# A change to a kernel

A Trainium2 kernel in raw Bass. Each change is traced through the code before it is run; then its result is given, and at the end why.

## The inputs

From the reference program:

~~~python
D_MODEL = 1024
BATCH = 1
SEQ = 512
DEPTH = 2
DEC_BATCH = 8
DEC_SEQ = 1
PAST_LEN = 2048
PAGE_SIZE = 128
N_MIXERS = 2
NSA_HEADS = 16
NSA_KV_HEADS = 4
HEAD_DIM = 64
NSA_GROUP = NSA_HEADS // NSA_KV_HEADS
NSA_Q = NSA_HEADS * HEAD_DIM
NSA_KV = NSA_KV_HEADS * HEAD_DIM
NSA_IN = NSA_Q + 6 * NSA_KV + 3 * NSA_HEADS
BLOCK = 64
TOP_BLOCKS = 16
N_LOCAL_BLOCKS = 2
WINDOW = 512
QUERY_BLOCK = 16
FORCE_SCORE = 1e4
HGRN_HEADS = 8
HGRN_DK = D_MODEL // HGRN_HEADS
HGRN_DV = D_MODEL // HGRN_HEADS
HGRN_CHUNK = 64
N_BUCKETS = 32
MAX_DISTANCE = 1024
D_FF = ((8 * D_MODEL + 3 * 256 - 1) // (3 * 256)) * 256
N_NSA = (DEPTH + 1) // 2
N_HGRN = DEPTH // 2
kernel_name = "nsa_hgrn2_hybrid_step"
_drawn_inputs = setup_inputs
def setup_inputs(seed: int = 0) -> dict:
    key = jax.random.key(seed)
    ks = jax.random.split(key, 24)
    n_pages = PAST_LEN // PAGE_SIZE
    n_used = DEC_BATCH * n_pages
    pool = n_used + (n_used + 3) // 4
    win_buf = min(WINDOW, PAST_LEN)
    nrm = jax.random.normal
    f32 = jnp.float32
    page_table = jax.random.permutation(ks[0], pool)[:n_used].reshape(DEC_BATCH, n_pages).astype(jnp.int32)
    return {
        "x_prompt": nrm(ks[1], (BATCH, SEQ, D_MODEL), f32),
        "x_sample": nrm(ks[2], (DEC_BATCH, DEC_SEQ, D_MODEL), f32),
        "cache_cmp_kv": nrm(ks[3], (N_NSA, pool, PAGE_SIZE, 2, NSA_KV_HEADS, HEAD_DIM), f32),
        "cache_slc_kv": nrm(ks[4], (N_NSA, pool, PAGE_SIZE, 2, NSA_KV_HEADS, HEAD_DIM), f32),
        "state_win_kv": nrm(ks[5], (N_NSA, DEC_BATCH, win_buf, 2, NSA_KV_HEADS, HEAD_DIM), f32),
        "state_hgrn": 0.5 * nrm(ks[6], (N_HGRN, DEC_BATCH, HGRN_HEADS, HGRN_DK, HGRN_DV), f32),
        "page_table": page_table,
        "norm_w": 1.0 + 0.05 * nrm(ks[7], (DEPTH, 4, D_MODEL), f32),
        "nsa_w_in": nrm(ks[8], (N_NSA, D_MODEL, NSA_IN), f32) * D_MODEL ** -0.5,
        "nsa_w_out": nrm(ks[9], (N_NSA, NSA_Q, D_MODEL), f32) * NSA_Q ** -0.5,
        "nsa_cmp_pe": 0.1 * nrm(ks[10], (N_NSA, 2, BLOCK, HEAD_DIM), f32),
        "nsa_cmp_w1": nrm(ks[11], (N_NSA, 2, BLOCK * HEAD_DIM, HEAD_DIM), f32) * (BLOCK * HEAD_DIM) ** -0.5,
        "nsa_cmp_w2": nrm(ks[12], (N_NSA, 2, HEAD_DIM, HEAD_DIM), f32) * HEAD_DIM ** -0.5,
        "rel_bias": 0.5 * nrm(ks[13], (N_BUCKETS, NSA_HEADS), f32),
        "hgrn_w_in": nrm(ks[14], (N_HGRN, D_MODEL, 4 * D_MODEL), f32) * D_MODEL ** -0.5,
        "hgrn_w_out": nrm(ks[15], (N_HGRN, D_MODEL, D_MODEL), f32) * D_MODEL ** -0.5,
        "hgrn_norm_w": 1.0 + 0.05 * nrm(ks[16], (N_HGRN, HGRN_DV), f32),
        "hgrn_lb_logits": nrm(ks[17], (DEPTH, HGRN_HEADS * HGRN_DK), f32),
        "ffn_w_gu": nrm(ks[18], (DEPTH, D_MODEL, 2 * D_FF), f32) * D_MODEL ** -0.5,
        "ffn_w_down": nrm(ks[19], (DEPTH, D_FF, D_MODEL), f32) * D_FF ** -0.5,
    }
def setup_inputs(seed=0):
    import zlib
    import numpy as np
    out = dict(_drawn_inputs(seed))
    spreads = {}
    factors = {}
    for name, (base, spread) in spreads.items():
        noise = np.random.default_rng([zlib.crc32(name.encode()), seed]).standard_normal(out[name].shape)
        drawn = base * np.exp(spread * noise) if base else spread * noise
        out[name] = __import__('jax').numpy.asarray(drawn.astype(out[name].dtype))
    for name, factor in factors.items():
        out[name] = (out[name] * factor).astype(out[name].dtype)
    return out
~~~

## The kernel

This version passes the check below. Parts that the changes do not touch are left out, as marked.

~~~python
import math
from contextlib import ExitStack
import numpy as np
import concourse.bass as bass
from concourse import mybir
F32 = mybir.dt.float32
F32R = mybir.dt.float32r
I32 = mybir.dt.int32
ALU = mybir.AluOpType
ACT = mybir.ActivationFunctionType
AX = mybir.AxisListType.X
P = 128
# ... lines 13 to 33 left out
HH = 8
# ... lines 35 to 40 left out
RING = 4
# ... lines 42 to 55 left out
    def wait(self, n=None):
# ... lines 57 to 60 left out
class Core:
    def __init__(self, nc, ctx):
# ... lines 63 to 69 left out
        self.ident = sb("ident", [P, P])
        self.ones = sb("ones", [P, P])
# ... lines 72 to 76 left out
        self.psum_free = [sem(f"unit_evacuated{s}") for s in range(RING)]
        self.loads = [0] * RING
        self.done = [0] * RING
        self.freed = [1] * RING
# ... lines 81 to 86 left out
def load_pages(eng, c, dst, src, first, count, loaded):
# ... lines 88 to 91 left out
    if count < 8:
        for x in range(count):
            one(x)
    else:
        with eng.Fori(0, count // 4) as i:
# ... lines 97 to 104 left out
def linear(c, name, w, n_units, subs, kcs, src, evac, nxt, scale=None, beside=None, norm=None, early=None, late=None, work=None, unrolled=False, first=None, start=0, opening=None, behind=None):
    nc = c.nc
    tiles = n_units * subs
    loops, rest = tiles // RING, tiles % RING
    per = 2 if work is not None else RING // subs
    base_load, base_done, base_free = list(c.loads), list(c.done), list(c.freed)
    cut_here = not isinstance(src, tuple)
    with ExitStack() as ctx:
        ps = first.ps if first is not None else \
            [ctx.enter_context(nc.psum_tensor(f"{name}_ps{j}", [P, 2, 512], F32)) for j in range(per)]
        if work is not None:
            work.use_banks(ps[2:4])
        wh, wl = first.ws if first is not None else \
            [ctx.enter_context(nc.sbuf_tensor(f"{name}_w_{n}", [P, 2, kcs * P], F32R)) for n in ("hi", "lo")]
# ... lines 119 to 125 left out
        if norm is not None:
            summed, inverse, rooted, scaled, squared, added, own_done = [nc.alloc_semaphore(f"{name}_{n}") for n in
# ... lines 128 to 157 left out
        def rounds_beside(eng, cut):
            hook = {nc.scalar: work.scalar, nc.vector: work.vector, nc.gpsimd: work.gpsimd}[eng]
            for n in range(tiles + 2):
                if n == 0:
                    continue
                if cut is not None and start < n < tiles:
# ... lines 164 to 175 left out
                if n <= tiles:
                    work.evac(eng, ps, (n - 1) % per, (n - 1) // per, tile_used)
            hook(eng, tiles + 2)
        def tile_used(eng, j, i):
            n = i * per + j
# ... lines 181 to 190 left out
        def _(sp):
# ... lines 192 to 198 left out
            if work is not None:
                for n in range(RING, tiles):
# ... lines 201 to 229 left out
        def _(act):
# ... lines 231 to 264 left out
        def _(dve):
# ... lines 266 to 325 left out
        def _(pool):
# ... lines 327 to 337 left out
        def _(pe):
            def one(s, i, opening=False):
                j, sub = s // subs, s % subs
                if work is not None:
                    n = i * RING + s
                    j = n % per
                    pe.wait_ge(c.psum_free[j], n // per + base_free[j])
                elif sub == 0:
                    pe.wait_ge(c.psum_free[j], i + base_free[j])
# ... lines 347 to 355 left out
                                             stop=(sub == subs - 1 and k == kcs - 1 and part == 2))
                    if work is not None and k == 3:
                        work.tensor(pe, 2 * n)
                last.then_inc(c.tile_done[s], 1)
                if work is not None:
                    work.tensor(pe, 2 * n + 1)
            def token_sums(bank, squares, start, stop):
                for h in range(2):
                    mm = pe.matmul(bank[:, h, 0:TH], c.ones[:, :], squares[:, h * TH:(h + 1) * TH], start=start, stop=stop)
                return mm
            if post is not None:
                token_sums(ps[3], ssq, True, True).then_inc(summed, 1)
            if first is not None:
                first.tensor(pe)
            if opening is not None:
                opening.tensor(pe, ps[RING - 1])
            if start == 0:
                one(0, 0, opening=True)
            for s in range(max(start, 1), RING):
                if s == 2 and norm is not None:
                    pe.wait_ge(added, kcs - 1)
                    pe.wait_ge(opening.ones_made, 1)
                    pe.wait_ge(c.psum_free[RING - 1], 1)
                    token_sums(ps[RING - 1], c.rstd, True, True).then_inc(summed, 1)
                if s == RING - 1 and norm is not None:
                    pe.wait_ge(own_done, 1)
                one(s, 0)
            if work is not None:
                for n in range(RING, tiles):
                    one(n % RING, n // RING)
                work.spread_out(pe)
            elif loops > 1:
                for i in repeat(pe, 1, loops, unrolled):
                    for s in range(RING):
                        one(s, i)
            for s in range(rest):
                one(s, loops)
    for s in range(RING):
        c.done[s] += loops + (s < rest)
        c.loads[s] += loops - 1 + (s < rest) + (nxt is not None)
        if s < per:
            c.freed[s] += loops + (s < rest // subs) if work is None else tiles // per
def evac_nsa(c, HT):
    def evac(eng, ps, j, i, ready):
        if eng is not c.nc.vector or j is None:
            return
        n = i * RING + j
        ready(eng, j, i)
        eng.tensor_tensor(pairs((c.XW[:, n, :] if n < KC else HT[:, n - KC, :])), ps[j][:, :, 0:TH], pairs(c.rstd[:, :]),
                          ALU.mult).then_inc(c.psum_free[j], 1)
    return evac
def evac_swiglu(c, Hh, Hl, a_t, g_t, sems):
    a_act, made, used = sems
    base_free = list(c.freed)
    def evac(eng, ps, j, i, ready):
        if j is None:
            if eng is c.nc.gpsimd:
                for m in range(2):
                    eng.sem_inc(used[m], 1)
            return
        m, is_g = j // 2, j % 2
        if eng is c.nc.vector:
            ready(eng, j, i)
            eng.wait_ge(used[m], i + 1)
            eng.tensor_tensor(pairs((g_t if is_g else a_t)[:, m, :]), ps[j][:, :, 0:TH], pairs(c.rstd[:, :]),
                              ALU.mult).then_inc(c.psum_free[j], 1)
        if eng is c.nc.scalar and not is_g:
            eng.wait_ge(c.psum_free[j], i + (base_free[j] + 1))
            eng.activation(a_t[:, m, :], a_t[:, m, :], ACT.Silu).then_inc(a_act[m], 1)
        if eng is c.nc.gpsimd and is_g:
# ... lines 426 to 428 left out
            eng.wait_ge(c.psum_free[j], i + (base_free[j] + 1))
# ... lines 430 to 438 left out
class Crossing:
    def __init__(self, c, name, Y, post_w, scale, xs, bank, sq, ssq, by_pool):
        sem = lambda n: c.nc.alloc_semaphore(f"{name}_{n}")
        self.c, self.Y, self.post_w, self.scale, self.xs = c, Y, post_w, scale, xs
        self.bank, self.sq, self.ssq, self.by_pool = bank, sq, ssq, by_pool
# ... lines 444 to 453 left out
    def sums(self, pe, h, x):
        pe.wait_ge(self.added, x + 1)
        pe.matmul(self.bank[:, h, 0:TH], self.c.ones[:, :], self.ssq[:, COLS[h]], start=True, stop=True)\
          .then_inc(self.summed, 1)
    def mean(self, dve, own, h):
        r = self.c.rstd[:, COLS[h]]
        own.link(dve.tensor_scalar(r, self.bank[:, h, 0:TH], 1.0 / D_MODEL, EPS, ALU.mult, ALU.add))
# ... lines 461 to 504 left out
    def gathered(self, pe):
        pe.wait_ge(self.x_added, KC)
        pe.wait_ge(self.inverse, 1)
        pe.matmul(self.bank[:, 0, 0:TH], self.c.ones[:, :], self.ssq[:, COLS[0]], start=True, stop=True)\
          .then_inc(self.pre_summed, 1)
    def add_squares(self, pe, h, k, buffers):
        n = h * KC + k
        pe.wait_ge(self.x_squared, n + 1)
        pe.matmul(self.bank[:, h, 0:TH], self.c.ones[:, :], self.sq[:, n % buffers, :], start=k == 0, stop=k == KC - 1)\
          .then_inc(self.x_added, 1)
class Layer:
# ... lines 516 to 518 left out
    def __init__(self, c, name, w, nxt, post_w, scale, hidden, xs, ws, sq, ssq, ps, x_ready=None, out=None):
        nc = c.nc
        sem = lambda n: nc.alloc_semaphore(f"{name}_{n}")
        self.c, self.w, self.nxt, self.hidden, self.xs, self.ps, self.sq, self.x_ready, self.out_y = \
            c, w, nxt, hidden, xs, ps, sq, x_ready, out
        self.ws = ws
        self.loads, self.done, self.freed = list(c.loads), list(c.done), list(c.freed)
# ... lines 526 to 542 left out
        for j in range(RING):
            c.freed[j] += 2
            c.done[j] += 2
        self.evac = evac_swiglu(c, hidden[0], hidden[1], a_t, g_t, (self.silu, sem("hidden_made"), self.used_h))
        for j in range(RING):
            c.done[j] += self.ROUNDS + self.DOWN // RING
            c.loads[j] += 1 + self.ROUNDS + self.DOWN // RING + (nxt is not None)
            c.freed[j] += self.ROUNDS + 2
# ... lines 551 to 560 left out
        evac, ready, ps, done = self.evac, self.ready, self.ps, self.done
# ... lines 562 to 606 left out
    def scalar(self, act):
        c, ps, Y, mid, end = self.c, self.ps, self.c.XW, self.mid, self.end
# ... lines 609 to 615 left out
        def out(n, half=None):
# ... lines 617 to 626 left out
            act.activation(y, src, ACT.Copy).then_inc(self.half_out if first else c.psum_free[j], 1)
        def down_out(u, half=None):
# ... lines 629 to 634 left out
            act.activation(y, src, ACT.Copy).then_inc(self.down_half_out if first else c.psum_free[j], 1)
# ... lines 636 to 644 left out
        act.activation(c.scrap[:, :], c.ones[:, 0:1], ACT.Sqrt)
# ... lines 646 to 678 left out
        for n in range(self.DOWN + 2):
# ... lines 680 to 684 left out
            if n == 2:
                act.wait_ge(self.used_h[0], self.ROUNDS + 1)
                act.wait_ge(self.used_h[1], self.ROUNDS + 1)
                act.activation(c.scrap[:, :], c.ones[:, 0:1], ACT.Sqrt)
# ... lines 689 to 713 left out
    def vector(self, dve):
# ... lines 715 to 759 left out
        for j in range(RING):
            dve.wait_ge(c.psum_free[j], self.freed[j] + 2)
# ... lines 762 to 768 left out
        own.link(dve.tensor_scalar(pairs(c.rstd[:, :]), mid.bank[:, :, 0:TH], 1.0 / D_MODEL, EPS, ALU.mult, ALU.add))
# ... lines 770 to 773 left out
        for n in range(self.DOWN + 2):
# ... lines 775 to 783 left out
            if n == 18:
                dve.wait_ge(end.rooted, 1)
                dve.wait_ge(self.down_half_out, RING)
                for j in range(RING):
                    dve.wait_ge(c.psum_free[j], self.freed[j] + self.base_down + 1)
# ... lines 789 to 800 left out
        for j in range(RING):
            dve.wait_ge(c.psum_free[j], self.freed[j] + self.base_down + 2)
# ... lines 803 to 818 left out
    def gpsimd(self, pool):
# ... lines 820 to 835 left out
        for j in range(RING):
            pool.wait_ge(c.psum_free[j], self.freed[j] + 2)
# ... lines 838 to 857 left out
        for j in range(RING):
            pool.wait_ge(c.psum_free[j], self.freed[j] + self.base_down + 2)
        end.pool_times(pool, 1, 2 if self.nxt is None else 3)
    def tensor(self, pe):
        c, ps, mid, end, done, freed = self.c, self.ps, self.mid, self.end, self.done, self.freed
        def products(bank, slot, parts, k, x, halves, start, stop):
            a = slice(k * P, (k + 1) * P)
            for part, (wt, xt) in enumerate(((self.w_hi, parts[0]), (self.w_hi, parts[1]), (self.w_lo, parts[0]))):
                for h in halves:
                    mm = pe.matmul(bank[:, h, 0:TH], wt[slot][:, a], xt[:, x, COLS[h]], start=start and part == 0,
# ... lines 868 to 872 left out
                if n == 0:
                    pe.wait_ge(self.s_lo, k + 1)
                    if k == 2:
                        pe.wait_ge(c.lo_cut[0], done[0] + 1)
                mm = products(ps[s], s, self.source, k, k, halves, k == 0, k == KC - 1)
                if n == RING and halves == (1,) and k == 3:
                    pe.wait_ge(self.half_out, RING)
                    mid.sums(pe, 0, 8)
            return mm
        def gate_up(bank, slot, halves=(0, 1), first=None, each=None):
            for k in range(KC):
                if first is not None:
                    pe.wait_ge(first.x_lo, halves[0] * KC + k + 1)
                mm = products(bank, slot, self.xs, k, k, halves, k == 0, k == KC - 1)
                if each is not None:
                    each(k)
            return mm
        def down(n, halves=(0, 1)):
            u = n // 2 if n < 4 * RING else n // 2 - RING
            sub = n % 2
            pe.wait_ge(c.lo_cut[n % RING], done[n % RING] + self.base_down + n // RING + 1)
            for k in range(SUBK):
                x = sub * SUBK + k
                if n == 1 and k >= SUBK - 2:
                    pe.wait_ge(self.used_h[x % 2], self.ROUNDS + 1)
                mm = products(ps[u % RING], n % 2, self.hidden, k, x, halves, sub == 0 and k == 0, sub == 1 and k == SUBK - 1)
                if n == 4 * RING and k == 3:
                    pe.wait_ge(self.down_half_out, RING)
                    end.sums(pe, 0, 8)
# ... lines 902 to 907 stand in the diff
            else:
                pe.wait_ge(c.lo_cut[n], done[n] + 1)
            pe.wait_ge(c.psum_free[n], freed[n])
            mixer(n).then_inc(c.tile_done[n], 1)
        for n in range(RING, 8):
            j = n % RING
            pe.wait_ge(c.lo_cut[j], done[j] + 2)
            pe.wait_ge(c.psum_free[j], freed[j] + 1)
            mixer(n, (0,)).then_inc(self.half_done, 1)
        for n in range(RING, 8):
            mixer(n, (1,)).then_inc(c.tile_done[n % RING], 1)
        for n in range(self.PRE):
            pe.wait_ge(c.lo_cut[n], done[n] + 3)
            if n == 0:
                pe.wait_ge(mid.inverse, 1)
                gate_up(ps[0], RING, (0,), first=mid)
                pe.wait_ge(c.psum_free[3], freed[3] + 2)
                mid.sums(pe, 1, 12)
            else:
                gate_up(ps[n], RING + n, (0,), each=lambda k: mid.add_squares(pe, 0, (n - 1) * 4 + k // 2, 3) if k % 2 else None)
        for n in range(self.PRE):
            pe.wait_ge(c.psum_free[n], freed[n] + 2)
            if n == 0:
                pe.wait_ge(mid.inverse, 2)
                gate_up(ps[0], RING, (1,), first=mid, each=lambda k: mid.add_squares(pe, 1, k - 1, 3) if k else None)\
                    .then_inc(c.tile_done[0], 1)
                mid.add_squares(pe, 1, KC - 1, 3)
            else:
                gate_up(ps[n], RING + n, (1,)).then_inc(c.tile_done[n], 1)
# ... lines 937 to 939 left out
        for s in range(RING):
            pe.wait_ge(c.lo_cut[s], done[s] + 4)
            pe.wait_ge(c.psum_free[s], freed[s] + 3)
            gate_up(ps[s], s % 2).then_inc(c.tile_done[s], 1)
        with pe.Fori(2, self.ROUNDS) as i:
            for s in range(RING):
                pe.wait_ge(c.lo_cut[s], i + (done[s] + 3))
                pe.wait_ge(c.psum_free[s], i + (freed[s] + 2))
# ... lines 948 to 950 left out
        for n in range(2 * RING):
            if n % 2 == 0:
                pe.wait_ge(c.psum_free[n // 2], freed[n // 2] + self.base_down)
            down(n).then_inc(c.tile_done[n % RING], 1)
        for n in range(2 * RING, 4 * RING):
            if n % 2 == 0:
                pe.wait_ge(c.psum_free[n // 2 % RING], freed[n // 2 % RING] + self.base_down + 1)
            down(n, (0,)).then_inc(c.tile_done[n % RING], 1)
        for n in range(4 * RING, 6 * RING):
            down(n, (1,)).then_inc(c.tile_done[n % RING], 1)
        if self.nxt is None:
            pe.wait_ge(c.psum_free[3], freed[3] + self.base_down + 2)
            end.sums(pe, 1, 12)
            return
        def second_sums(k):
            if k == 5:
                pe.wait_ge(c.psum_free[3], freed[3] + self.base_down + 2)
                end.sums(pe, 1, 12)
        for n in range(2):
            pe.wait_ge(c.lo_cut[n], done[n] + self.base_down + self.DOWN // RING + 1)
            pe.wait_ge(end.inverse, 1)
            gate_up(ps[n], n, (0,), first=end, each=second_sums if n == 0 else None)
        for n in range(2):
            pe.wait_ge(c.psum_free[n], freed[n] + self.base_down + 2)
            pe.wait_ge(end.inverse, 3)
            if n == 0:
                gate_up(ps[0], 0, (1,), first=end, each=lambda k: end.add_squares(pe, 1, k - 1, 3) if k else None)\
                    .then_inc(c.tile_done[0], 1)
                end.add_squares(pe, 1, KC - 1, 3)
            else:
                gate_up(ps[n], n, (1,), first=end).then_inc(c.tile_done[n], 1)
        pe.wait_ge(end.inverse, 4)
PAGES_A_CHUNK = 16
CHUNKS = ((0, 16), (1, 16), (2, 11), (3, 11), (0, 10), (1, 16), (2, 11), (3, 16), (0, 11), (1, 10))
HALF_CHUNKS = 5
# ... lines 986 to 991 stand in the diff
    return flat[:, at:at + n].rearrange(f"p ({' '.join(names)}) -> p {' '.join(names)}", **dict(zip(names[1:], shape[1:])))
class Attention:
    def __init__(self, c, ctx, HT, kcT, vcS, arena):
        nc = c.nc
        sb = lambda n, s: ctx.enter_context(nc.sbuf_tensor(n, s, F32))
        self.HT, self.kcT, self.vcS, self.arena = HT, kcT, vcS, arena
        self.x_flat = c.X[:, :, :].rearrange("p k t -> p (k t)")
        self.ring_flat = c.ring[:, :, :].rearrange("p r n -> p (r n)")
        self.rows_c = sb("kv_slot", [P, PAGES_A_CHUNK * 512])
        self.T_bias = carve(self.rows_c, NB * 4 * P, 2, 2, SEQ)
        self.Vtok = carve(self.rows_c, NB * 4 * P + 4 * SEQ, TILES, 4 * P)
        self.qz = carve(HT[:, CK_U:CK_U + 4, :].rearrange("p u t -> p (u t)"), 0, 512)
        self.gT = sb("gT", [P, TILES, 48])
        self.PT = sb("block_probsT", [P, SEQ])
        self.BDv = sb("block_values_diagonal", [P, 8, 2, HD])
        self.Vnew = sb("Vnew", [NB, 4 * P])
        self.bias = sb("sample_bias", [P, PAST + WIN + NBLK + 1])
        self.gates = sb("sample_gates", [P, 3])
        self.slots = [carve(self.x_flat, 0, NB, 4 * P), carve(self.ring_flat, 0, NB, 4 * P), carve(self.rows_c, 0, NB, 4 * P),
                      carve(arena, 0, NB, 4 * P)]
        self.slot_in = [nc.alloc_semaphore(f"slot{x}_loaded") for x in range(SLOTS)]
        self.win_out = [nc.alloc_semaphore(f"window_out{n}") for n in range(WIN_BANKS)]
        self.k_patched, self.v_patched = nc.alloc_semaphore("window_k_patched"), nc.alloc_semaphore("window_v_patched")
        self.bias_in = [nc.alloc_semaphore(f"bias_tiles{x}_loaded") for x in range(2)]
def load_bias_tiles(eng, d, at, u):
    src = bass.AP(d["bias_skew"].tensor, P - 1 + 2 * u * SKEW, [[HEADS * SKEW - 1, P], [SKEW, 2], [1, SEQ]])
    eng.dma_start(at.T_bias[:, u % 2], src).then_inc(at.bias_in[u % 2], 16)
class Opening:
    def __init__(self, c, d, tabs, oh, R, loaded, small, row_out):
        nc = c.nc
        sem = lambda n: nc.alloc_semaphore(f"opening_{n}")
        self.c, self.d, self.tabs, self.oh, self.R, self.loaded, self.small, self.row_out = c, d, tabs, oh, R, loaded, small, row_out
        self.x_in = [sem(f"x_loaded{k}") for k in range(KC)]
        self.norm_in, self.rows_in, self.pages_in, self.ones_made, self.made, self.moved = [sem(n) for n in
            ("norm_w_loaded", "onehot_loaded", "pages_loaded", "ones", "row_products", "rows_scaled")]
    def sync(self, sp):
        c, d = self.c, self.d
        sp.dma_start(c.nw[:, :, :, :], d["norm_w"]).then_inc(self.norm_in, 16)
        load_tile(sp, c, d["nsa_w_in"], 0, 0, KC)
        for k in range(KC):
            sp.dma_start(c.X[:, k, :], d["x"][:, k, :]).then_inc(self.x_in[k], 16)
        for s in range(1, RING):
            load_tile(sp, c, d["nsa_w_in"], s, s, KC)
        sp.wait_ge(self.pages_in, 16)
    def scalar(self, act):
        c, d = self.c, self.d
        act.dma_start(self.oh, d["onehot_rows"][:, 0]).then_inc(self.rows_in, 16)
        act.dma_start(self.tabs[:, :], d["tabs"]).then_inc(self.rows_in, 16)
        act.dma_start(c.pages[:, :], d["page_table"]).then_inc(self.pages_in, 16)
        for dst, src in self.small:
            act.dma_start(dst, d[src]).then_inc(self.loaded, 16)
        act.wait_ge(self.ones_made, 1)
        act.activation(c.scrap[:, :], c.ones[:, 0:1], ACT.Copy)
        act.wait_ge(self.norm_in, 16)
    def gpsimd(self, pool):
        c = self.c
        pool.memset(c.ones[:, :], 1.0).then_inc(self.ones_made, 1)
        for s in range(RING - 1):
            pool.sem_inc(c.psum_free[s], 1)
# ... lines 1051 to 1056 stand in the diff
              .then_inc(self.made, 1)
    def rows(self, eng, bank):
        c = self.c
        if eng is c.nc.vector:
            for j in range(2):
                eng.wait_ge(self.made, j + 1)
                eng.tensor_scalar(self.R[:, j * 512:(j + 1) * 512], bank[0:16, j, :], HD ** 0.5, None, ALU.mult)\
                   .then_inc((self.moved, c.psum_free[RING - 1])[j], 1)
        if eng is c.nc.scalar:
            eng.wait_ge(self.moved, 1)
            eng.wait_ge(c.psum_free[RING - 1], 1)
            eng.dma_start(self.d["bias_scratch"], self.R).then_inc(self.row_out, 16)
def compress(c, d, at, tabs, first_in, ring_in, w1, w1_in, kcBD, v_rep, skew_out, kv_saved):
    nc = c.nc
    HT = at.HT
    NCH = len(CHUNKS)
    TP = BLOCK // 2
    PR = GP * PBLK
    with ExitStack() as ctx:
        sem = lambda n: nc.alloc_semaphore(f"cmp_{n}")
        ring = at.ring_flat
        z = carve(at.bias, 0, 2, TP, 2, PR + 1)
        small = ctx.enter_context(nc.sbuf_tensor("cmp_small", [P, 720], F32))
        hid = [carve(small, 0, 512), carve(c.rstd, 0, 512)]
        hid_new = carve(small, 512, 2, PR)
        mask = carve(small, 544, 16)
        mx, sm = carve(small, 560, TILES * HEADS), carve(small, 624, TILES * HEADS)
        pe_w = carve(small, 688, 2)
        S = carve(at.kcT, 0, TILES * HEADS, PBLK)
# ... lines 1086 to 1089 left out
        ps_c = [ctx.enter_context(nc.psum_tensor(f"cmp_ps{j}", [P, 512], F32)) for j in range(2)]
# ... lines 1091 to 1112 left out
        taken = lambda s, last: sum(slot == s for slot, _ in CHUNKS[:last + 1])
# ... lines 1114 to 1121 left out
        def load_chunk(eng, g, who):
            first, count = share(g, who)
# ... lines 1124 to 1126 left out
            for x in range(first, first + count):
# ... lines 1128 to 1132 left out
        def _(sp):
# ... lines 1134 to 1160 left out
        def _(pool):
# ... lines 1162 to 1167 left out
        def _(pe):
            def chunk(g):
# ... lines 1170 to 1175 left out
                bank, at_col = ps_c[g // HALF_CHUNKS], (first_page(g) - first_page(g // HALF_CHUNKS * HALF_CHUNKS)) * 8
                for t in range(TP):
                    for kv in range(2):
                        col = kv * 256 + t * 8
                        mm = pe.matmul(bank[kv * HD:(kv + 1) * HD, at_col:at_col + n * 8], w1[:, kv, t, :],
# ... lines 1181 to 1188 left out
            def values(i, bank):
                for j, u in enumerate((SV_U, SV_U + 1, WV_U, WV_U + 1)):
                    mm = pe.transpose(bank[:, j * P:(j + 1) * P], HT[:, u, i * P:(i + 1) * P], c.ident[:, :])
# ... lines 1192 to 1212 left out
            def turn_scores():
                pe.wait_ge(bias_out, 1)
                pe.wait_ge(tok_out, 2)
                for r in range(2):
                    pe.wait_ge(score_rows_out, r + 1)
                    for i in range(TILES):
                        mm = pe.transpose(b[2 + r][:, i * P:(i + 1) * P], score_row[:, r, i * P:(i + 1) * P], c.ident[:, :])
# ... lines 1220 to 1224 left out
            for i in range(TILES):
                mm = pe.transpose(b[3][:, i * 48:(i + 1) * 48], sg[:, i * P:(i + 1) * P], c.ident[0:48, 0:48])
            mm.then_inc(gates_turned, 1)
            for j, u in enumerate((SV_U, SV_U + 1, WV_U, WV_U + 1)):
                mm = pe.transpose(b[4][0:NB, j * P:(j + 1) * P], HT[:, u, SEQ:T], c.ident[:, :])
# ... lines 1230 to 1261 left out
            for i in range(TILES):
                mm = pe.transpose(b[3][:, i * P:(i + 1) * P],
                                  S[:, i * HEADS:(i + 1) * HEADS, :].rearrange("p h n -> p (h n)"), c.ident[:, :])
# ... lines 1265 to 1277 left out
        def _(act):
# ... lines 1279 to 1321 left out
        def _(dve):
# ... lines 1323 to 1420 left out
def score_pairs(turns):
    pairs = []
    for t in reversed(turns):
# ... lines 1424 to 1426 left out
def attention(c, d, at):
# ... lines 1428 to 1435 left out
    with ExitStack() as ctx:
# ... lines 1437 to 1458 left out
        ps_v = ctx.enter_context(nc.psum_tensor("pa_sample_values", [P, 512], F32))
# ... lines 1460 to 1475 left out
        def units(s, h):
            _, _, tiles = of(s)
            k, col = first_unit(s) + h * len(tiles), 0
            for x, i in enumerate(tiles):
# ... lines 1480 to 1497 left out
        def _(sp):
# ... lines 1499 to 1530 left out
        def _(pe):
            def scores(s):
                u, br, tiles = of(s)
# ... lines 1534 to 1537 left out
                for h in range(2):
                    rows = slice(h * HD, (h + 1) * HD)
                    for _, i, col, w in units(s, h):
# ... lines 1541 to 1543 left out
            def turn(s):
                n = bank_of.get(s)
                for h in range(2):
# ... lines 1547 to 1549 left out
                    for j in range(width(s) // P):
                        mm = pe.transpose(ps_t[h][:, j * P:(j + 1) * P], E[h][s % 4][:, j * P:(j + 1) * P], c.ident[:, :])
                    if n is not None and h == 0:
                        pe.wait_ge(s_exp, n + 1)
                        mm = pe.transpose(ps_t[0][:, 3 * P:4 * P], Es[n % 2], c.ident[:, :])
                    if s == BLOCKS_TURN:
                        pe.wait_ge(blocks_ready, 2)
                        mm = pe.transpose(ps_t[h][:, 3 * P:4 * P], Pcmp[:, h], c.ident[:, :])
                    mm.then_inc(turned[h], 1)
            def mix(s):
                u, br, tiles = of(s)
                if s % 6 == 0:
                    if u:
                        pe.wait_ge(merged, u)
                    pe.matmul(ps_o[:, :], at.BDv[:, u].rearrange("p g n -> p (g n)"), at.PT[:, :], start=True, stop=False,
                              skip_group_check=True)
# ... lines 1566 to 1574 left out
                for i in tiles:
                    for j in range(i + 1):
                        for h in range(2):
                            mm = pe.matmul(ps_o[h * HD:(h + 1) * HD, i * P:(i + 1) * P],
                                           v[:, j, vcol + h * HD:vcol + (h + 1) * HD],
                                           ET[h][s % 3][:, col + j * P:col + (j + 1) * P], start=False,
                                           stop=s % 6 == 5 and j == i, skip_group_check=True)
                            if i == tiles[-1] and j == i:
                                mm.then_inc(mixed[h], 1)
                    col += (i + 1) * P
            def sample_products(out, n_cols, key):
                for par in range(2):
                    for g in range(GP):
                        for q in range(4):
                            first = q * P + par * 64 + g * 32
                            mm = pe.matmul(out[32 * q:32 * q + 32, 0:n_cols], qz[:, first:first + 32], key(2 * q + par, g),
                                           start=par == 0 and g == 0, stop=par == 1 and g == 1, skip_group_check=True)
# ... lines 1592 to 1605 left out
            def sample_mix(n, s):
# ... lines 1607 to 1609 left out
                for par in range(2):
                    for q in range(4):
                        mm = pe.matmul(ps_v[32 * q:32 * q + 32, par * 2 * P:(par + 1) * 2 * P],
                                       ET[0][s % 3][:, 3 * P + 32 * q:3 * P + 32 * q + 32], values(n, 2 * q + par),
                                       start=True, stop=True, skip_group_check=True)
                mm.then_inc(s_mixed, 1)
            def blocks_mix(s):
                values_free(s)
                for par in range(2):
                    pe.matmul(ps_v[:, 0:2 * P], ET[par][s % 3][:, 3 * P:4 * P],
                              at.vcS[:, :].rearrange("p (g x n) -> p x g n", g=GP, x=2)[:, par], start=par == 0, stop=par == 1,
                              skip_group_check=True)
                pe.matmul(ps_v[:, 2 * P:4 * P], bmaskT, at.Vnew[:, 0:2 * P], start=True, stop=True, skip_group_check=True)\
                  .then_inc(s_mixed, 1)
            def blocks_scores():
                sample_products(ps_v, NBLK, lambda b, g: at.kcT[:, b * PAGES * 4:(b + 1) * PAGES * 4]
                                .rearrange("p (n x) -> p n x", x=4)[:, :, 2 * g:2 * g + 2])
                sample_products(ps_v[:, NBLK:NBLK + 1], 1, lambda b, g: HT[:, SK_U + g, SEQ + b:SEQ + b + 1])\
                    .then_inc(blocks_scored, 1)
            for p in range(PAIRS + 2):
                for s in (2 * p, 2 * p + 1):
                    if s < STEPS:
                        scores(s)
                if p == 0:
                    blocks_scores()
                if p == 1:
                    pe.wait_ge(const_in, 64)
                    pe.wait_ge(blocks_ready, 1)
                    pe.matmul(ps_v[:, 64:64 + NBLK], gsum, pc, start=True, stop=True).then_inc(imp_made, 1)
                if p >= 2:
                    turn(2 * p - 3)
                    mix(2 * p - 4)
                if p in scored_in:
                    sample_scores(scored_in[p], p)
                if p >= 2:
                    mix(2 * p - 3)
                if p >= 1 and 2 * p - 2 < STEPS:
                    turn(2 * p - 2)
            pe.wait_ge(s_done, 1)
            for g in range(GP):
                for par in range(2):
# ... lines 1651 to 1656 stand in the diff
                for k, i, col, w in units(s, h):
                    act.wait_ge(biased, k + 1)
                    act.activation(E[h][s % 4][:, col:col + w], Sb[h][s % 2][:, col:col + w], ACT.Exp,
                                   bias=nm[:, k:k + 1], scale=-1.0, accum_out=rs[:, k:k + 1]).then_inc(expd, 1)
            def turned_copy(t):
                w = 512 if t == BLOCKS_TURN else width(t)
                act.wait_ge(turned[1], t + 1)
                if t >= 3:
                    act.wait_ge(mixed[1], t - 2)
                act.activation(ET[1][t % 3][:, 0:w], ps_t[1][:, 0:w], ACT.Copy).then_inc(turned_out[1], 1)
            def sample_exponentials(n):
                act.wait_ge(s_biased, n + 1)
                if n:
                    before = rows_nm[:, n - 1:n] if n != WIN_BANKS else new_nm[:, :]
                    act.activation(fade[:, n:n + 1], before, ACT.Exp, bias=rows_nm[:, n:n + 1], scale=-1.0)
                if n >= 2:
                    act.wait_ge(turned[0], TURN[n - 2] + 1)
                act.activation(Es[n % 2], Ss[n % 2], ACT.Exp, bias=rows_nm[:, n:n + 1], scale=-1.0,
                               accum_out=rows_sum[:, n:n + 1]).then_inc(s_exp, 1)
            for p in range(PAIRS + 3):
                m = 2 * p - 4
                if m > 0 and m % 6 == 0:
                    act.wait_ge(mixed[1], m)
                    act.activation(c.XW[:, m // 6 - 1, 0:SEQ], ps_o[:, :], ACT.Copy).then_inc(merged, 1)
                if 0 <= m < STEPS:
                    turned_copy(m)
                if 2 * p < STEPS:
                    exponentials(2 * p, 0)
# ... lines 1685 to 1699 left out
        def _(pool):
# ... lines 1701 to 1708 left out
        def _(dve):
# ... lines 1710 to 1721 left out
            def add(n, s):
# ... lines 1723 to 1727 left out
                if n == 0:
                    own(dve.tensor_copy(l, rows_sum[:, 0:1]))
                    dve.tensor_copy(acc, ps_v[:, :]).then_inc(s_added, 1)
                else:
# ... lines 1732 to 1735 left out
                    dve.scalar_tensor_tensor(acc, acc, fade[:, n:n + 1], ps_v[:, :], ALU.mult, ALU.add).then_inc(s_added, 1)
            def add_blocks(s):
                dve.wait_ge(s_mixed, order.index(s) + 1)
                own(dve.memset(total[:, 1:2], 1.0))
                own(dve.tensor_copy(acc_s.rearrange("p (a n) -> p a n", a=2), ps_v[:, 2 * P:4 * P].unsqueeze(1)
                                    .broadcast_to([P, 2, 2 * P])))
                own.wait()
                dve.tensor_copy(cmpO, ps_v[:, 0:2 * P]).then_inc(s_added, 1)
            def blocks_first():
                col = PAST + WIN
                dve.wait_ge(blocks_scored, 1)
                dve.tensor_tensor_reduce(Sc, ps_v[:, 0:NBLK], at.bias[:, col:col + NBLK], -1.0, 3e38, ALU.add, ALU.min,
                                         cmp_nm[:, :]).then_inc(blocks_shifted, 1)
                own.link(dve.scalar_tensor_tensor(new_nm[:, :], ps_v[:, NBLK:NBLK + 1], -1.0,
# ... lines 1750 to 1763 left out
            def blocks_third():
                dve.wait_ge(imp_made, 1)
                dve.tensor_copy(score[:, 0:NBLK], ps_v[:, 64:64 + NBLK]).then_inc(imp_read, 1)
# ... lines 1767 to 1792 left out
            def scales(t):
                u, br, tiles = of(t)
                k, n = first_unit(t), len(tiles)
                dve.wait_ge(expd, k + 2 * n)
                dve.reciprocal(sc[:, k:k + 2 * n], rs[:, k:k + 2 * n]).then_inc(inverted, 1)
                g = at.gT[:, tiles[0]:tiles[0] + n, 16 * (br + 1) + 2 * u:16 * (br + 1) + 2 * u + 2].rearrange("p i g -> p g i")
# ... lines 1799 to 1860 left out
class Recurrence:
    def __init__(self, c, ctx, d, gate, onw):
# ... lines 1863 to 1868 left out
        self.base_free = list(c.freed)
# ... lines 1870 to 1876 left out
        self.S = sb("S", [P, TILES - 1, P])
# ... lines 1878 to 1891 left out
        self.v_saved, self.sampled, self.decayed, self.stepped, self.s_out_made, self.s_out_copied = [sem(n) for n in
# ... lines 1893 to 1908 left out
    def use_banks(self, pairs_of_banks):
        self.near_banks, self.out_banks = pairs_of_banks
        self.B0, self.B1, self.turns, self.O = [b[:, j, :] for b in pairs_of_banks for j in range(2)]
    def evacuated(self, eng, n):
        eng.wait_ge(self.c.psum_free[n % 2], self.base_free[n % 2] + n // 2 + 1)
# ... lines 1914 to 1926 left out
    def evac(self, eng, ps, j, i, ready):
# ... lines 1928 to 1942 left out
        eng.tensor_tensor(pairs(dst), ps[j][:, :, 0:TH], pairs(c.rstd[:, :]), ALU.mult).then_inc(c.psum_free[j], 1)
# ... lines 1944 to 1979 left out
    def scalar(self, act, n):
# ... lines 1981 to 1986 left out
        if phase == 0:
            if 0 <= hb < HH:
# ... lines 1989 to 1991 left out
                act.activation(self.vt[hb % 2][:, :], self.turns, ACT.Copy).then_inc(self.v_out, 1)
            if 0 <= hc < HH:
# ... lines 1994 to 2015 left out
                act.activation(self.kt[:, :], self.turns, ACT.Copy).then_inc(self.ke_out, 1)
# ... lines 2017 to 2063 left out
            act.wait_ge(self.rooted, 1)
            act.activation(self.rms_parts[0][:, :], self.rms[:, :], ACT.Copy).then_inc(self.rms_hi, 1)
    def copy_rows(self, act, h):
        act.wait_ge(self.rows_made, h + 1)
        act.activation(self.vb[h % 2][:, 0:2, :].rearrange("p r v -> p (r v)"), self.turns[:, 0:2 * P], ACT.Copy)\
           .then_inc(self.rows_copied, 1)
    def pick_rows(self, act, h):
        act.wait_ge(self.s_out_made, h + 1)
        act.activation(self.c.XW[:, h, SEQ:T], self.turns[:, 2 * P:4 * P:32], ACT.Copy).then_inc(self.s_out_copied, 1)
    def squares(self, act, heads):
        for h in heads:
            act.wait_ge(self.out_copied, h + 1)
            act.wait_ge(self.s_out_copied, h + 1)
            act.activation(self.sq[h][:, :], self.c.XW[:, h, :], ACT.Square).then_inc(self.squared, 1)
    def sum_squares(self, pe, heads):
        for h in heads:
            pe.wait_ge(self.squared, h + 1)
            for x in range(2):
                mm = pe.matmul(self.near_banks[0:HH, x, 0:TH], self.head_of[:, h, :], self.sq[h][:, COLS[x]], start=h == 0,
                               stop=h == HH - 1, skip_group_check=True)
            mm.then_inc(self.squares_in, 1)
    def spread_out(self, pe):
        pe.wait_ge(self.rms_lo, 1)
        for h in range(HH):
            if h >= 2:
                pe.wait_ge(self.normed, h - 1)
            for x in range(2):
                for part in range(2):
# ... lines 2092 to 2097 stand in the diff
            dve.wait_ge(self.squared, h + 1)
            dve.wait_ge(self.gate_made, h + 1)
            dve.scalar_tensor_tensor(y, y, self.onw[:, 0:1], self.gate[:, h, :], ALU.mult, ALU.mult).then_inc(self.gated, 1)
    def norm_heads(self, dve, heads):
        for h in heads:
            y = self.c.XW[:, h, :]
            dve.wait_ge(self.gated, h + 1)
            dve.wait_ge(self.spread_in, h + 1)
            dve.tensor_tensor(pairs(y), pairs(y), (self.out_banks, self.near_banks)[h % 2][:, :, 0:TH], ALU.mult)\
               .then_inc(self.normed, 1)
    def gpsimd(self, pool, n):
        period, phase = self.heads(n)
        hb, hc = period - 1, period - 2
        if n == 1:
            pool.memset(self.A[:, :], 0.0).then_inc(self.cleared, 1)
            pool.memset(self.near[:, :, :], 0.0).then_inc(self.cleared, 1)
        if n == 4:
            pool.memset(self.head_of[:, :, :], 0.0).then_inc(self.norm_consts, 1)
            pool.tensor_copy(self.head_to[:, :, :], self.c.ident[0:HH, 0:HH].unsqueeze(2).broadcast_to([HH, HH, P]))\
                .then_inc(self.norm_consts, 1)
            pool.wait_ge(self.norm_consts, 2)
            pool.memset(self.head_of[:, :, :].rearrange("p a b -> p (a b)")[:, 0:HH * HH:HH + 1], 1.0).then_inc(self.norm_consts, 1)
        if n == 5:
            pool.memset(self.q_pad[:, :, :], 0.0).then_inc(self.q_padded, 1)
        if phase == 0:
            self.raise_keys(pool, hb, 0)
            self.raise_keys(pool, hc, 6)
            self.raise_keys(pool, hb, 1)
# ... lines 2126 to 2175 left out
    def pick(self, dve, h, bank, levels):
        for x in levels:
            if h or x:
                dve.wait_ge(self.near_done, h * len(FINE) + x)
            src = bank[:, x % 4 * P:(x % 4 + 1) * P].rearrange("p (i t) -> p i t", i=TILES)
# ... lines 2181 to 2195 left out
    def vector(self, dve, n):
# ... lines 2197 to 2223 left out
        if phase == 1:
# ... lines 2225 to 2231 left out
            if 0 <= hc < HH:
# ... lines 2233 to 2235 left out
                own(dve.tensor_copy(self.S[:, 0, :], self.turns[:, 0:P]))
                for i in range(1, TILES):
                    dst = self.S[:, i, :] if i < TILES - 1 else self.S_out[:, hc, :]
                    own.wait()
                    ins = dve.scalar_tensor_tensor(dst, self.S[:, i - 1, :], self.decays(hc, P)[:, i:i + 1],
                                                   self.turns[:, i * P:(i + 1) * P], ALU.mult, ALU.add)
# ... lines 2242 to 2284 left out
    def near_level(self, pe, h, x, queries):
        bank, K = (self.B0, self.B1)[x // 4], self.K[h % 2]
        for i in range(TILES):
            for b in range(4):
                t = slice(i * P + 32 * b, i * P + 32 * b + 32)
                mm = pe.matmul(bank[32 * b:32 * b + 32, x % 4 * P + 32 * i:x % 4 * P + 32 * i + 32], K[:, t], queries[:, t],
                               start=True, stop=True, skip_group_check=True)
# ... lines 2292 to 2295 left out
    def sample_out(self, pe, h):
        pe.wait_ge(self.stepped, h + 1)
        pe.wait_ge(self.q_padded, h + 2)
        for r in range(2):
            for j in range(4):
                b = r * 4 + j
                mm = pe.matmul(self.turns[32 * j:32 * j + 32, r * P:(r + 1) * P], self.q_pad[:, b, :], self.state[h % 3][:, b, :],
                               start=True, stop=True, skip_group_check=True)
        mm.then_inc(self.rows_made, 1)
    def turn_rows(self, pe, h):
        pe.wait_ge(self.rows_copied, h + 1)
        for r in range(2):
            mm = pe.transpose(self.turns[:, (2 + r) * P:(3 + r) * P], self.vb[h % 2][:, r, :], self.c.ident[:, :])
        mm.then_inc(self.s_out_made, 1)
    def tensor(self, pe, point):
# ... lines 2311 to 2314 left out
        if point == 60:
            pe.wait_ge(self.s_out_copied, HH - 1)
# ... lines 2317 to 2325 left out
        if at == 0:
            if is_b:
# ... lines 2328 to 2333 left out
                if period >= 4:
                    pe.wait_ge(self.s_out_copied, period - 3)
                self.evacuated(pe, HEAD_TILES * hb + 2)
                for i in range(TILES):
                    mm = pe.transpose(self.turns[:, i * P:(i + 1) * P], self.v[hb % 2][:, i * P:(i + 1) * P], self.c.ident[:, :])
                mm.then_inc(self.v_turned, 1)
            if is_c:
                self.risen(pe, hc, 5)
                K, Q = self.K[hc % 2], self.Q[hc % 2]
                for i in range(TILES):
                    mm = pe.matmul(self.B1[64 * (i // 2):64 * (i // 2) + 64, 384 + 64 * (i % 2):448 + 64 * (i % 2)],
                                   K[:, i * P:i * P + 64], Q[:, i * P + 64:(i + 1) * P], start=True, stop=True,
                                   skip_group_check=True)
                mm.then_inc(self.level[6], 1)
        if at == 1:
# ... lines 2349 to 2351 left out
            if is_c:
# ... lines 2353 to 2355 left out
                elif hs >= 0 and period >= 4:
                    pe.wait_ge(self.s_out_copied, period - 3)
                for i in range(TILES):
                    mm = pe.transpose(self.turns[:, i * P:(i + 1) * P], self.K[hc % 2][:, i * P:(i + 1) * P], self.c.ident[:, :])
                mm.then_inc(self.ke_turned, 1)
        if at == 2:
# ... lines 2362 to 2364 left out
            if is_c:
                pe.wait_ge(self.ke_out, hc + 1)
                for i in range(TILES):
                    t = slice(i * P, (i + 1) * P)
                    mm = pe.matmul(self.turns[:, t], self.kt[:, t], self.vt[hc % 2][:, t], start=True, stop=True)
# ... lines 2370 to 2396 left out
        if at == 5 and is_b:
            self.risen(pe, hb, 4)
            K, Q = self.K[hb % 2], self.Q[hb % 2]
            for i in range(TILES):
                for b in (0, 2):
                    s = i * P + 32 * b
                    mm = pe.matmul(self.B1[32 * b:32 * b + 32, 256 + 32 * i:288 + 32 * i], K[:, s:s + 32],
                                   Q[:, s + 32:s + 64], start=True, stop=True, skip_group_check=True)
            mm.then_inc(self.level[5], 1)
def program(nc, d):
    with ExitStack() as top:
        c = Core(nc, top)
        c.pages = top.enter_context(nc.sbuf_tensor("pages", [1, NB * PAGES], I32))
# ... lines 2410 to 2413 left out
        def layer(i, ctx, banks, w_mix, nxt, scale, x_ready=None, out=None):
            f32r = lambda n, s: ctx.enter_context(nc.sbuf_tensor(f"layer{i}_{n}", s, F32R))
            ps = [banks.enter_context(nc.psum_tensor(f"layer{i}_ps{j}", [P, 2, 512], F32)) for j in range(RING)]
# ... lines 2417 to 2423 left out
        with ExitStack() as nsa:
# ... lines 2425 to 2436 left out
            opening = Opening(c, d, tabs, carve(HT[0:N_BUCKETS + 1, 4:6, :].rearrange("p u t -> p (u t)"), 0, 1024),
                              carve(HT[0:16, 11:13, :].rearrange("p u t -> p (u t)"), 0, 1024), loaded,
                              ((c.ident[:, :], "ident"), (onw[:, :], "hgrn_norm_w")), row_out)
# ... lines 2440 to 2457 left out
            def store_unit(sp, tile):
                sp.wait_ge(c.psum_free[tile % RING], tile // RING + 2)
                sp.dma_start(d["kv_out"][:, tile - KC], HT[:, tile - KC, :]).then_inc(kv_saved, 16)
            def ring_pages(sp, first, count):
                for x in range(first, first + count):
# ... lines 2463 to 2466 left out
            def store_last(sp, slot):
                pages, tiles = (((0, 2), (18, 19)), ((2, 3), (13, 14, 15)), ((5, 3), (16,)), ((8, 3), (17,)))[slot]
                ring_pages(sp, *pages)
                for tile in tiles:
# ... lines 2471 to 2512 left out
def unit_tiles(w, subs, kcs):
    K, N = w.shape
    a = w.reshape(subs, kcs, P, N // P, P)
    return np.ascontiguousarray(a.transpose(3, 0, 2, 1, 4).reshape(N // P * subs, P, kcs * P))
def shape_constants():
    s = np.arange(P)
    out = {
        "ident": np.eye(P, dtype=np.float32),
# ... lines 2521 to 2523 left out
        "head_mask": np.kron(np.eye(16, dtype=np.float32), np.ones((PBLK, 1), np.float32)),
        "batch_mask": np.kron(np.eye(NB, dtype=np.float32), np.ones((HEADS, 1), np.float32)),
        "batch_rows": np.kron(np.eye(NB, dtype=np.float32), np.ones((1, HEADS), np.float32)),
# ... lines 2527 to 2612 left out
~~~

## The check

Each version is built for the chip and then run in the instruction-level simulator with its race detector on. The run must end, and the outputs must be finite and agree with the reference within bounds. A version can fail by a data race, a semaphore race, a deadlock, NaN or inf, wrong values, a read of memory that it has not written, or a refusal by the build. The simulator fills memory that was never written with NaN and refuses most reads of bytes that still belong to an earlier tile.

## Change 1, to the kernel above

~~~diff
--- before.py
+++ after.py
@@ -902,6 +902,8 @@
                 if self.nxt is not None and n == self.DOWN - 1 and k == 3:
                     end.gathered(pe)
             return mm
+        pe.wait_ge(c.psum_free[RING - 1], freed[RING - 1])
+        busy(pe, ps[RING - 1][:, 0, :], c.ident[:, :], 4)
         for n in range(RING):
             if n == 0:
                 pe.wait_ge(self.first_lo, 1)
@@ -986,6 +988,9 @@
 EARLY_CHUNKS = 3
 def first_page(g):
     return sum(n for _, n in CHUNKS[:g])
+def busy(pe, bank, matrix, count):
+    for _ in range(count):
+        pe.matmul(bank[:, 0:P], matrix, matrix, start=True, stop=True, skip_group_check=True)
 def carve(flat, at, *shape):
     n = math.prod(shape)
     names = [f"d{j}" for j in range(len(shape))]
@@ -1051,6 +1056,8 @@
     def source_in(self, act, k):
         act.wait_ge(self.x_in[k], 16)
     def tensor(self, pe, bank):
+        pe.wait_ge(self.ones_made, 1)
+        busy(pe, bank[:, 0, :], self.c.ones[:, :], 8)
         pe.wait_ge(self.rows_in, 32)
         for j in range(2):
             pe.matmul(bank[0:16, j, :], self.tabs[:, 0:16], self.oh[:, j * 512:(j + 1) * 512], start=True, stop=True)\
@@ -1651,6 +1658,7 @@
                     mm = pe.matmul(ps_s[0][:, g * P:(g + 1) * P], O[:, par, g * P:(g + 1) * P], par_ident[:, par, :],
                                    start=par == 0, stop=par == 1)
             mm.then_inc(s_turned, 1)
+            busy(pe, ps_v, c.ident[:, :], 5)
         @block.scalar
         def _(act):
             def exponentials(s, h):
@@ -2092,6 +2100,8 @@
                     mm = pe.matmul((self.out_banks, self.near_banks)[h % 2][:, x, 0:TH], self.head_to[:, h, :],
                                    self.rms_parts[part][:, COLS[x]], start=part == 0, stop=part == 1)
             mm.then_inc(self.spread_in, 1)
+        pe.wait_ge(self.s_out_copied, HH)
+        busy(pe, self.turns, self.c.ident[:, :], 6)
     def gate_heads(self, dve, heads):
         for h in heads:
             y = self.c.XW[:, h, :]
~~~

### Trace

1. The hunks, in order.
   - `Layer.tensor`: a wait on `c.psum_free[3]` for `freed[3]`, then four matmuls of `c.ident` into `ps[3][:, 0, 0:128]`.
   - New helper `busy`: `count` matmuls, [128,128] by [128,128], into `bank[:, 0:P]`, start and stop both True, no increment.
   - `Opening.tensor`: a wait `ones_made >= 1`, then eight matmuls of `c.ones` into `ps[3][:, 0, 0:128]`.
   - `attention`, PE tail: five matmuls of `c.ident` into `ps_v[:, 0:128]` after `s_turned`.
   - `spread_out` tail, outside the head loop: a wait `s_out_copied >= 8`, then six matmuls of `c.ident` into `self.turns[:, 0:128]`.

2. Operands of `busy`. Both come from SBUF, 128 partitions, contraction 128. The output is 128 fp32 columns, 512 bytes, inside one 2 KiB bank. `c.ident` and `c.ones` already serve as PE operands. `busy` is a module-level name resolved at call time, so its position after `Layer` does no harm.

3. Layer entry. Can the early wait stall? PE later waits for the same value at n = 3, `pe.wait_ge(c.psum_free[n], freed[n])`, before its first write there. Could the supply of that value depend on mixers 0 to 2? `self.freed` is a copy of `c.freed` taken before the layer's own additions, so it counts only earlier evacuations. For layer 0: 2608 columns give 21 tiles (20 full and a part), loops = 5, `freed[3]` = 1 + 5 = 6, and slot 3 is evacuated five times after the opening's one. No mixer is needed. `mixer(3)` then overwrites with start at k == 0, on the same engine, whose matmuls complete in program order. The block join before the layer is left out.

4. Opening. `pool.memset(c.ones[:, :], 1.0).then_inc(self.ones_made, 1)` is Pool's first instruction, with no wait before it, so PE is released and reads written bytes. The bank is then overwritten by `pe.matmul(bank[0:16, j, :], ... start=True`; DVE reads only `bank[0:16, j, :]` after `made`. Later, `token_sums` waits on `psum_free[3] >= 1` and starts its own group. Nobody reads the filler.

5. Attention tail. Does a reader of `ps_v` remain? The adds (`acc`, `acc_s`, `cmpO`) feed the sample output `O`, and PE passes `pe.wait_ge(s_done, 1)` before turning `O`. The increment of `s_done` is left out, but `O` read by PE needs those sums finished. The turned output is in `ps_s[0]`, which is another tensor. No printed line shows a conflict.

6. Spread tail: which bank is `turns`? `self.near_banks, self.out_banks = pairs_of_banks`, from `ps[2:4]`, so near is ps[2] and out is ps[3]. The list `[b[:, j, :] for b in pairs_of_banks for j in range(2)]` gives B0 = near 0, B1 = near 1, turns = out 0, O = out 1. Thus `turns[:, 0:128]` is `out_banks[:, 0, 0:128]`.

7. Head loop by hand, with T = 520 and TH = 260.
   - h = 0 writes out_banks columns 0:260 of both banks; h = 1 writes near_banks. No `normed` wait.
   - h = 2 waits `normed >= 1`, then rewrites out_banks.
   - h = 6 waits `normed >= 5` (heads 0 to 4 read), writes out_banks, and raises `spread_in` to 7.
   - h = 7 waits `normed >= 6` (heads 0 to 5 read), writes near_banks, and raises `spread_in` to 8.
   
   After the loop PE knows only that head 5 has been normed. Head 6 is still to be read from out_banks.

8. Does the new wait cover that read? `s_out_copied` comes from `pick_rows`, the ACT copy of `turns[:, 2*P:4*P:32]`. `squares` already waits for it per head, and the statistics being spread come after those squares. So it is met long before and says nothing about `norm_heads`. DVE does `dve.wait_ge(self.spread_in, h + 1)` and reads `(self.out_banks, self.near_banks)[h % 2][:, :, 0:TH]`; for h = 6 that includes out 0, columns 0:128. `normed` reaches 7 only when that read ends, and PE never waits for 7 before `busy`. The write and the read share bytes and a bank with no order between them. The Trainium skill's PSUM page says any two engines on one bank and quadrant must be kept apart by a semaphore.

9. Weighing. The missing `normed >= 7` is a missing edge on every schedule. If the filler lands first, head 6 is also scaled by identity entries, but that finite error would follow the unordered access. No new wait can deadlock. The race detector should report the PE write to `turns` against DVE's head 6 read.

Verdict before the run: it fails with a data race (chance of passing: 3 in 100).

### Result

The version failed with a data race.

~~~text
PsumBankConflict: PSUM bank conflict (core 0): DVE READ(layer0_ps3) and the earlier PE WRITE(layer0_ps3) both use PSUM bank 6, partitions 0-31, and nothing orders them: the earlier instruction is PE instruction #9389 and engine DVE is only synchronized with PE instructions through #9379.
Prior Instruction I-17749 :  PE Matmult out=[dt.float32@layer0_ps3_set:[[1024, 128], [1, 128]]] in=[dt.float32@ident_set:[[128, 128], [1, 128]], dt.float32@ident_set:[[128, 128], [1, 128]]] start_tensor_calc=True stop_tensor_calc=True tile_size=(128, 128) tile_position=(0, 0) 
Current Instruction I-11968 : DVE TensorTensor wait:S[rec_norm_spread]>=7 out=[dt.float32@mixer_out_set+3120:[[4160, 128], [1, 520]]] in=[dt.float32@mixer_out_set+3120:[[4160, 128], [1, 520]], dt.float32@layer0_ps3_set:[[1024, 128], [512, 2], [1, 260]]] op=AluOpType.mult  update:S[rec_norm_done]++1
~~~

## Trying a fix

Steps 7 to 9 found it. The DVE wait `rec_norm_spread` >= 7 is head 6's read of `layer0_ps3`; PE #9389 is a filler matmul of `c.ident`, with DVE ordered only through #9379. `s_out_copied` cannot order that read; `self.normed >= HH - 1` does.

~~~diff
--- before.py
+++ after.py
@@ -2101,5 +2101,5 @@
                                    self.rms_parts[part][:, COLS[x]], start=part == 0, stop=part == 1)
             mm.then_inc(self.spread_in, 1)
-        pe.wait_ge(self.s_out_copied, HH)
+        pe.wait_ge(self.normed, HH - 1)
         busy(pe, self.turns, self.c.ident[:, :], 6)
     def gate_heads(self, dve, heads):
~~~

`normed` reaches 7 when heads 0 to 6 have been read; head 7 reads `near_banks`, which the filler leaves alone. From PE, DVE's `norm_heads` needs only `spread_in`, already raised to 8, so no wait cycle appears. The eighth increment follows the seven counted ones on DVE. The remaining risk is a second conflict hidden by the first, at the entry of layer 1, where the likely block join should order the filler. Chance of passing: 90 in 100.

The patched version passed the check.

The pass confirms that waiting for head 6's read frees the bank for the six fillers; the patched version was not run on a chip. The patch cures the fault and keeps every filler; it gives up the overlap of those six with head 6's product. The forecast's block join before layer 1 was a guess at left-out lines. In the patched version the other fillers passed together with this one, so its pass proves none of them alone.

## Why change 1 failed

The deciding rule, that two engines on one PSUM bank and quadrant need an order, stands in the message and in the Trainium skill's PSUM page. That page reports a collision error and wrong reads on trn2, so a run on a chip could end with that error or with wrong values. Before the change, `spread_out` had no PE write after head 7's spread, which goes to the near banks, so head 6's factors stayed untouched.

The trace in hindsight. The forecast was right. Steps 6 to 8 decided it: the alias of `turns` to `out_banks`, the last wait `normed >= 6`, and the irrelevance of `s_out_copied`.

Step 5 rested on left-out lines for the increment of `s_done`, and step 3 left the block join open. The patched version keeps the fillers of layer entry, opening and attention tail and passes the same check, which settles those doubts for the simulator only.

To carry over. When matmuls are appended after a loop that alternates banks and waits two heads behind, check that they are ordered, directly or through other waits, after the last reader of the chosen bank, resolving view names such as `turns` to the physical bank. A wait on an older reader of the same view does not cover a later one.
